# Start-up of layer 0: order of the input loads, tensor-engine warm-up, and the first token-tile turns and weight splits

A Trainium2 kernel in raw Bass, reviewed for correctness before it was run.

## The reference

~~~python
import math
import jax
import jax.numpy as jnp
from jax import lax
import numpy as np
D_MODEL = 1024
BATCH = 1
SEQ = 256
DEPTH = 2
MEM_LEN = 256
ROPE_THETA = 500000.0
ROPE_FRAC = 4
LN_EPS = 1e-5
NEG_INF = -1e30
DEEPNORM_ALPHA = (2 * DEPTH) ** 0.25
DEEPNORM_BETA = (8 * DEPTH) ** -0.25
A_HEADS = 4
A_QK_DIM = D_MODEL // 32
A_V_DIM = 2 * A_QK_DIM
A_QBLK = 128
B_HEADS = 6
B_HEAD_DIM = D_MODEL // 16
B_GROUPS = ((128, 1), (512, 4), (2048, 16))
C_HEADS = 4
C_K_DIM = 3 * D_MODEL // 64
C_V_DIM = 3 * D_MODEL // 32
C_GATE_RANK = 16
C_GATE_TAU = 16.0
C_CHUNK = 16
IN_SPLITS = (
    A_HEADS * 2 * A_QK_DIM, A_HEADS * 2 * A_QK_DIM, A_HEADS * A_V_DIM,
    B_HEADS * B_HEAD_DIM, B_HEADS * B_HEAD_DIM, B_HEADS * B_HEAD_DIM,
    C_HEADS * C_K_DIM, C_HEADS * C_K_DIM, C_HEADS * C_V_DIM, C_HEADS * C_V_DIM,
    C_GATE_RANK,
)
IN_BOUNDS = tuple(int(c) for c in np.cumsum((0,) + IN_SPLITS))
IN_COLS = IN_BOUNDS[-1]
VALUE_SLOTS = (2, 5, 8)
XA_HEADS = 4
XA_HEAD_DIM = D_MODEL // XA_HEADS
F_DENSE = ((8 * D_MODEL // 3 + 127) // 128) * 128
N_EXPERTS = 8
TOP_K = 2
F_MOE = 7 * D_MODEL // 2
N_DENSE = (DEPTH + 1) // 2
N_MOE = DEPTH // 2
kernel_name = 'hybrid_diff_dilated_gla_deepnorm_moe'
def layer_norm(x, g, b):
    xf = x.astype(jnp.float32)
    mu = xf.mean(-1, keepdims=True)
    var = jnp.square(xf - mu).mean(-1, keepdims=True)
    return ((xf - mu) * lax.rsqrt(var + LN_EPS) * g + b).astype(x.dtype)
def rms_norm(x, g):
    xf = x.astype(jnp.float32)
    return (xf * lax.rsqrt(jnp.mean(xf * xf, -1, keepdims=True) + LN_EPS) * g).astype(x.dtype)
def apply_partial_rope(x, positions):
    rot = x.shape[-1] // ROPE_FRAC
    inv_freq = ROPE_THETA ** (-jnp.arange(0, rot, 2, dtype=jnp.float32) / rot)
    ang = positions.astype(jnp.float32)[..., None] * inv_freq
    bshape = ang.shape[:2] + (1,) * (x.ndim - 3) + ang.shape[-1:]
    cos = jnp.cos(ang).reshape(bshape).astype(x.dtype)
    sin = jnp.sin(ang).reshape(bshape).astype(x.dtype)
    x1, x2, xp = x[..., :rot // 2], x[..., rot // 2:rot], x[..., rot:]
    return jnp.concatenate([x1 * cos - x2 * sin, x2 * cos + x1 * sin, xp], axis=-1)
def diff_attention(q, k, v, lam, lam_init, norm_g):
    bsz, seq, heads, _, dqk = q.shape
    nqb = seq // A_QBLK
    scale = dqk ** -0.5
    q_blocks = q.reshape(bsz, nqb, A_QBLK, heads, 2, dqk).transpose(1, 0, 2, 3, 4, 5)
    starts = jnp.arange(nqb, dtype=jnp.int32) * A_QBLK
    kpos = jnp.arange(seq, dtype=jnp.int32)
    def one_block(args):
        qb, start = args
        s = jnp.einsum('bqhmd,bkhmd->bhmqk', qb, k, preferred_element_type=jnp.float32) * scale
        qpos = start + jnp.arange(A_QBLK, dtype=jnp.int32)
        causal = kpos[None, :] <= qpos[:, None]
        p = jax.nn.softmax(jnp.where(causal, s, NEG_INF), axis=-1)
        a = p[:, :, 0] - lam * p[:, :, 1]
        return jnp.einsum('bhqk,bkhd->bqhd', a.astype(v.dtype), v)
    o = lax.map(one_block, (q_blocks, starts))
    o = o.transpose(1, 0, 2, 3, 4).reshape(bsz, seq, heads, v.shape[-1])
    return rms_norm(o, norm_g) * (1.0 - lam_init)
def dilated_group(q, k, v, window, dilation):
    bsz, seq, heads, dh = q.shape
    span = window // dilation
    sub_len = seq // dilation
    nb = -(-sub_len // span)
    pad = nb * span - sub_len
    def to_blocks(t):
        t = t.reshape(bsz, sub_len, dilation, heads, dh).transpose(0, 2, 3, 1, 4)
        t = jnp.pad(t, ((0, 0), (0, 0), (0, 0), (0, pad), (0, 0)))
        return t.reshape(bsz, dilation, heads, nb, span, dh)
    def with_prev(t):
        prev = jnp.pad(t, ((0, 0), (0, 0), (0, 0), (1, 0), (0, 0), (0, 0)))[:, :, :, :-1]
        return jnp.concatenate([prev, t], axis=4)
    qb = to_blocks(q)
    kk = with_prev(to_blocks(k))
    vv = with_prev(to_blocks(v))
    s = jnp.einsum('brhnqd,brhnkd->brhnqk', qb, kk, preferred_element_type=jnp.float32) * dh ** -0.5
    qi = jnp.arange(span)[:, None]
    ki = jnp.arange(2 * span)[None, :]
    dist = qi + span - ki
    band = (dist >= 0) & (dist <= span)
    has_prev = (jnp.arange(nb) > 0)[:, None, None] | (ki >= span)[None]
    valid = band[None] & has_prev
    s = jnp.where(valid, s, NEG_INF)
    m = s.max(-1, keepdims=True)
    p = jnp.exp(s - m)
    l = p.sum(-1, keepdims=True)
    o = jnp.einsum('brhnqk,brhnkd->brhnqd', (p / l).astype(v.dtype), vv)
    lse = (m + jnp.log(l))[..., 0]
    def from_blocks(t):
        t = t.reshape((bsz, dilation, heads, nb * span) + t.shape[5:])[:, :, :, :sub_len]
        t = jnp.moveaxis(t, 3, 1)
        return t.reshape((bsz, seq, heads) + t.shape[4:])
    return from_blocks(o), from_blocks(lse)
def dilated_attention(q, k, v):
    outs, lses = zip(*[dilated_group(q, k, v, w, r) for (w, r) in B_GROUPS])
    wts = jax.nn.softmax(jnp.stack(lses, axis=0), axis=0)
    return jnp.einsum('gbsh,gbshd->bshd', wts.astype(q.dtype), jnp.stack(outs, axis=0))
def gla_chunked(q, k, v, log_a):
    bsz, seq, heads, dk = q.shape
    dv = v.shape[-1]
    n = seq // C_CHUNK
    def to_chunks(t):
        return t.astype(jnp.float32).reshape(bsz, n, C_CHUNK, heads, t.shape[-1]).transpose(0, 3, 1, 2, 4)
    q, k, v, log_a = map(to_chunks, (q, k, v, log_a))
    q = q * dk ** -0.5
    b = jnp.cumsum(log_a, axis=3)
    causal = jnp.tril(jnp.ones((C_CHUNK, C_CHUNK), dtype=bool))
    diff = b[:, :, :, :, None, :] - b[:, :, :, None, :, :]
    decay = jnp.exp(jnp.where(causal[:, :, None], diff, NEG_INF))
    scores = jnp.einsum('bhnid,bhnjd,bhnijd->bhnij', q, k, decay)
    o_intra = jnp.einsum('bhnij,bhnjv->bhniv', scores, v)
    b_last = b[:, :, :, -1]
    u = jnp.einsum('bhncd,bhncv->bhndv', k * jnp.exp(b_last[:, :, :, None] - b), v)
    def step(state, inp):
        g, u_n = inp
        return jnp.exp(g)[..., None] * state + u_n, state
    init = jnp.zeros((bsz, heads, dk, dv), jnp.float32)
    _, s_prev = lax.scan(step, init, (jnp.moveaxis(b_last, 2, 0), jnp.moveaxis(u, 2, 0)))
    s_prev = jnp.moveaxis(s_prev, 0, 2)
    o_inter = jnp.einsum('bhncd,bhndv->bhncv', q * jnp.exp(b), s_prev)
    return (o_intra + o_inter).transpose(0, 2, 3, 1, 4).reshape(bsz, seq, heads, dv)
def hybrid_mixer(x, positions, w_in, lam_q1, lam_k1, lam_q2, lam_k2, lam_init,
                 diff_g, gla_wa2, gla_ba, gla_g, w_out):
    bsz, seq, _ = x.shape
    h = x @ w_in
    qa, ka, va, qb, kb, vb, qc, kc, vc, gc, rc = jnp.split(h, IN_BOUNDS[1:-1], axis=-1)
    qa = apply_partial_rope(qa.reshape(bsz, seq, A_HEADS, 2, A_QK_DIM), positions)
    ka = apply_partial_rope(ka.reshape(bsz, seq, A_HEADS, 2, A_QK_DIM), positions)
    va = va.reshape(bsz, seq, A_HEADS, A_V_DIM)
    f32 = jnp.float32
    lam = (jnp.exp(jnp.sum(lam_q1.astype(f32) * lam_k1.astype(f32)))
           - jnp.exp(jnp.sum(lam_q2.astype(f32) * lam_k2.astype(f32))) + lam_init)
    oa = diff_attention(qa, ka, va, lam, lam_init, diff_g)
    qb = apply_partial_rope(qb.reshape(bsz, seq, B_HEADS, B_HEAD_DIM), positions)
    kb = apply_partial_rope(kb.reshape(bsz, seq, B_HEADS, B_HEAD_DIM), positions)
    vb = vb.reshape(bsz, seq, B_HEADS, B_HEAD_DIM)
    ob = dilated_attention(qb, kb, vb)
    log_a = jax.nn.log_sigmoid((rc @ gla_wa2 + gla_ba).astype(f32)) / C_GATE_TAU
    oc = gla_chunked(qc.reshape(bsz, seq, C_HEADS, C_K_DIM), kc.reshape(bsz, seq, C_HEADS, C_K_DIM),
                     vc.reshape(bsz, seq, C_HEADS, C_V_DIM), log_a.reshape(bsz, seq, C_HEADS, C_K_DIM))
    oc = rms_norm(oc, gla_g).astype(x.dtype) * jax.nn.silu(gc.reshape(bsz, seq, C_HEADS, C_V_DIM))
    o = jnp.concatenate([oa.reshape(bsz, seq, -1), ob.reshape(bsz, seq, -1),
                         oc.reshape(bsz, seq, -1)], axis=-1)
    return o @ w_out
def memory_cross_attention(x, mem, wq, wkv, wo):
    bsz, seq, _ = x.shape
    q = (x @ wq).reshape(bsz, seq, XA_HEADS, XA_HEAD_DIM)
    k, v = jnp.split(mem @ wkv, 2, axis=-1)
    k = k.reshape(bsz, mem.shape[1], XA_HEADS, XA_HEAD_DIM)
    v = v.reshape(bsz, mem.shape[1], XA_HEADS, XA_HEAD_DIM)
    s = jnp.einsum('bqhd,bkhd->bhqk', q, k, preferred_element_type=jnp.float32) * XA_HEAD_DIM ** -0.5
    p = jax.nn.softmax(s, axis=-1)
    o = jnp.einsum('bhqk,bkhd->bqhd', p.astype(v.dtype), v).reshape(bsz, seq, D_MODEL)
    return o @ wo
def swiglu(x, w13, w2):
    gate, up = jnp.split(x @ w13, 2, axis=-1)
    return (jax.nn.silu(gate) * up) @ w2
def moe_swiglu(x, router, w13, w2):
    logits = (x @ router).astype(jnp.float32)
    top_vals, top_idx = lax.top_k(logits, TOP_K)
    top_w = jax.nn.softmax(top_vals, axis=-1)
    gates = jnp.einsum('bsk,bske->bse', top_w, jax.nn.one_hot(top_idx, N_EXPERTS, dtype=jnp.float32))
    out = jnp.zeros_like(x)
    for e in range(N_EXPERTS):
        out = out + gates[..., e:e + 1].astype(x.dtype) * swiglu(x, w13[e], w2[e])
    return out
def setup_inputs(seed: int = 0) -> dict:
    key = jax.random.key(seed)
    ks = jax.random.split(key, 28)
    def nrm(k, shape, scale):
        return jax.random.normal(k, shape, jnp.float32) * scale
    def gain(k, shape):
        return 1.0 + 0.02 * jax.random.normal(k, shape, jnp.float32)
    def bias(k, shape):
        return 0.02 * jax.random.normal(k, shape, jnp.float32)
    col_scale = np.ones((IN_COLS,), np.float32)
    for slot in VALUE_SLOTS:
        col_scale[IN_BOUNDS[slot]:IN_BOUNDS[slot + 1]] = DEEPNORM_BETA
    offset = jax.random.randint(ks[2], (BATCH, 1), 0, 4096, dtype=jnp.int32)
    positions = (offset + jnp.arange(SEQ, dtype=jnp.int32)[None, :]).astype(jnp.int32)
    ds = D_MODEL ** -0.5
    return {
        'x': nrm(ks[0], (BATCH, SEQ, D_MODEL), 1.0),
        'mem': nrm(ks[1], (BATCH, MEM_LEN, D_MODEL), 1.0),
        'positions': positions,
        'w_in': nrm(ks[3], (DEPTH, D_MODEL, IN_COLS), ds) * jnp.asarray(col_scale),
        'lam_q1': nrm(ks[4], (DEPTH, A_QK_DIM), 0.1),
        'lam_k1': nrm(ks[5], (DEPTH, A_QK_DIM), 0.1),
        'lam_q2': nrm(ks[6], (DEPTH, A_QK_DIM), 0.1),
        'lam_k2': nrm(ks[7], (DEPTH, A_QK_DIM), 0.1),
        'diff_norm_g': gain(ks[8], (DEPTH, A_V_DIM)),
        'gla_wa2': nrm(ks[9], (DEPTH, C_GATE_RANK, C_HEADS * C_K_DIM), C_GATE_RANK ** -0.5),
        'gla_ba': nrm(ks[10], (DEPTH, C_HEADS * C_K_DIM), 0.1),
        'gla_norm_g': gain(ks[11], (DEPTH, C_V_DIM)),
        'w_out': nrm(ks[12], (DEPTH, D_MODEL, D_MODEL), ds * DEEPNORM_BETA),
        'ln_mix_g': gain(ks[13], (DEPTH, D_MODEL)),
        'ln_mix_b': bias(ks[14], (DEPTH, D_MODEL)),
        'xa_wq': nrm(ks[15], (DEPTH, D_MODEL, D_MODEL), ds),
        'xa_wkv': jnp.concatenate([nrm(ks[16], (DEPTH, D_MODEL, D_MODEL), ds),
                                   nrm(ks[17], (DEPTH, D_MODEL, D_MODEL), ds * DEEPNORM_BETA)], axis=-1),
        'xa_wo': nrm(ks[18], (DEPTH, D_MODEL, D_MODEL), ds * DEEPNORM_BETA),
        'ln_xa_g': gain(ks[19], (DEPTH, D_MODEL)),
        'ln_xa_b': bias(ks[20], (DEPTH, D_MODEL)),
        'ffd_w13': nrm(ks[21], (N_DENSE, D_MODEL, 2 * F_DENSE), ds * DEEPNORM_BETA),
        'ffd_w2': nrm(ks[22], (N_DENSE, F_DENSE, D_MODEL), F_DENSE ** -0.5 * DEEPNORM_BETA),
        'moe_router': nrm(ks[23], (N_MOE, D_MODEL, N_EXPERTS), ds),
        'moe_w13': nrm(ks[24], (N_MOE, N_EXPERTS, D_MODEL, 2 * F_MOE), ds * DEEPNORM_BETA),
        'moe_w2': nrm(ks[25], (N_MOE, N_EXPERTS, F_MOE, D_MODEL), F_MOE ** -0.5 * DEEPNORM_BETA),
        'ln_ffn_g': gain(ks[26], (DEPTH, D_MODEL)),
        'ln_ffn_b': bias(ks[27], (DEPTH, D_MODEL)),
    }
def reference(x, mem, positions, w_in, lam_q1, lam_k1, lam_q2, lam_k2, diff_norm_g, gla_wa2, gla_ba,
              gla_norm_g, w_out, ln_mix_g, ln_mix_b, xa_wq, xa_wkv, xa_wo, ln_xa_g, ln_xa_b,
              ffd_w13, ffd_w2, moe_router, moe_w13, moe_w2, ln_ffn_g, ln_ffn_b):
    for l in range(DEPTH):
        lam_init = 0.8 - 0.6 * math.exp(-0.3 * l)
        mix = hybrid_mixer(x, positions, w_in[l], lam_q1[l], lam_k1[l], lam_q2[l], lam_k2[l], lam_init,
                           diff_norm_g[l], gla_wa2[l], gla_ba[l], gla_norm_g[l], w_out[l])
        x = layer_norm(DEEPNORM_ALPHA * x + mix, ln_mix_g[l], ln_mix_b[l])
        xa = memory_cross_attention(x, mem, xa_wq[l], xa_wkv[l], xa_wo[l])
        x = layer_norm(DEEPNORM_ALPHA * x + xa, ln_xa_g[l], ln_xa_b[l])
        if l % 2 == 0:
            f = swiglu(x, ffd_w13[l // 2], ffd_w2[l // 2])
        else:
            f = moe_swiglu(x, moe_router[l // 2], moe_w13[l // 2], moe_w2[l // 2])
        x = layer_norm(DEEPNORM_ALPHA * x + f, ln_ffn_g[l], ln_ffn_b[l])
    return x
_drawn_inputs = setup_inputs
def setup_inputs(seed=0):
    import zlib
    import numpy as np
    out = dict(_drawn_inputs(seed))
    spreads = {}
    factors = {'lam_q1': 5.85,
     'lam_k1': 2.85,
     'lam_q2': 8.0,
     'lam_k2': 4.877,
     'diff_norm_g': 23.648,
     'gla_wa2': 2.9,
     'gla_ba': 7.247,
     'gla_norm_g': 21.625}
    for name, (base, spread) in spreads.items():
        noise = np.random.default_rng([zlib.crc32(name.encode()), seed]).standard_normal(out[name].shape)
        drawn = base * np.exp(spread * noise) if base else spread * noise
        out[name] = jnp.asarray(drawn.astype(out[name].dtype))
    for name, factor in factors.items():
        out[name] = (out[name] * factor).astype(out[name].dtype)
    return out
~~~

## The kernel before

This version passed the check below.

Parts that the change does not touch are left out, as marked.

~~~python
import math
from contextlib import ExitStack
import numpy as np
import concourse.bass as bass
from concourse import mybir
F32 = mybir.dt.float32
I32 = mybir.dt.int32
F32R = mybir.dt.float32r
ALU = mybir.AluOpType
ACT = mybir.ActivationFunctionType
AX = mybir.AxisListType.X
P = 128
D = 1024
S = 256
T = S // P
KC = D // P
N = 512
DEPTH = 2
ALPHA = (2 * DEPTH) ** 0.25
EPS = 1e-5
NEG = -1e30
THETA = 500000.0
AH, AQ, AV = 4, 32, 64
BH, BD = 6, 64
CH, CK, CV, CR = 4, 48, 96, 16
TAU = 16.0
XH, XD = 4, 256
A_Q, A_K, A_VAL = 0, 256, 512
B_Q, B_K, B_VAL = 768, 1152, 1536
C_Q, C_K, C_VAL, C_G, C_RANK = 1920, 2112, 2304, 2688, 3072
IN_COLS = 3088
F_DENSE = 2816
NE, F_MOE = 8, 3584
EXTRA = 3
ROPE = 8
RAW_SLOTS = 7
DENSE_SLOTS = 5
SPLIT_SLOTS = 3
HALF = KC * N // 2
IN_P, KV_P, OUT_P, Q_P, O_P = 6, 4, 2, 2, 2
MIX_PANELS = IN_P + KV_P + OUT_P + Q_P + O_P
FFN_CHUNKS = -(-F_DENSE // N)
# ... lines 43 to 45 left out
DENSE_HALVES = [(l, n, g) for l in range(DEPTH) for n in range(L1 if l == 0 else MIX_PANELS)
                for g in range(1 if n == L1 - 1 else 2)]
SPLIT_HALVES = [(l, n, g) for l, n, g in DENSE_HALVES if not IN_P <= n < IN_P + KV_P]
HALF_AT = {name: i for i, name in enumerate(DENSE_HALVES)}
SPLIT_AT = {name: i for i, name in enumerate(SPLIT_HALVES)}
HIGH_SLOTS = 5
LAST_SLOTS = 4
# ... lines 53 to 70 left out
HIGH_HOME = high_homes()
HIGH_BEFORE = {name: max((m for m in SPLIT_HALVES[:i] if HIGH_HOME[m] == HIGH_HOME[name]), default=None)
               for i, name in enumerate(SPLIT_HALVES)}
MOE_PAIRS = F_MOE // N
ITEM_HALVES = 6 * MOE_PAIRS
UNITS = 7
TURNED_AT = [4 * n + 11 for n in range(MOE_PAIRS - 1)] + [35]
GATHERED_AT = [37, 40]
SCATTERED_AT = [4, 5, 10, 11]
ADDED_AT = [7, 8, 13, 14]
EXTRAS_AT = [8, 11, 15, 19, 23]
LEVELS = 7
GSTEPS = LEVELS + 2
MAGIC = 1.5 * 2.0 ** 23
# ... lines 85 to 110 left out
def bass_decoder(nc, a, out):
    ctx = ExitStack()
    with ctx:
        def sb(name, shape, dt=F32):
            return ctx.enter_context(nc.sbuf_tensor(name, shape, dt))
        def sem(name):
            return ctx.enter_context(nc.semaphore(name))
        with ExitStack() as scope:
            ring_r = scope.enter_context(nc.sbuf_tensor("ring_r", [P, RAW_SLOTS, HALF], F32R))
# ... lines 120 to 122 left out
        ln_gb = sb("ln_gb", [P, 2, D])
        square = sb("square", [P, 4, P])
        ident, before, ones, place = (square[:, n, :] for n in range(4))
        rows = sb("rows", [P, ROPE + NE + NE * NE])
        freq = rows[:, 0:ROPE]
# ... lines 128 to 135 left out
        lg = sb("lg", [P, 2, T, NE])
        above = sb("above", [P, 2, T, NE, NE])
        order = sb("order", [P, T, NE])
        oh = sb("oh", [P, 2, T, NE])
# ... lines 140 to 148 left out
        with ExitStack() as scope:
            def sbe(name, shape, dt=F32):
                return scope.enter_context(nc.sbuf_tensor(name, shape, dt))
# ... lines 152 to 166 left out
        with ExitStack() as scope:
            def twin(name, shape):
                return scope.enter_context(nc.sbuf_tensor(name, shape, F32R))
# ... lines 170 to 235 left out
        ps = ctx.enter_context(nc.psum_tensor("ps", [P, 8, N], F32))
        x_in, mem_in = sem("x_in"), sem("mem_in")
        pos_in, const_in = sem("pos_in"), sem("const_in")
        ln_in = sem("ln_in")
# ... lines 240 to 278 left out
        hT_psum = [sem(f"hT_psum{t}") for t in range(T)]
        hT_sb = [sem(f"hT_sb{t}") for t in range(T)]
        w2_ready = sem("w2_ready")
        logit_psum, chosen_ready = sem("logit_psum"), sem("chosen_ready")
        rank2_psum, count_psum = sem("rank2_psum"), sem("count_psum")
        gate_diff, gate_exp = sem("gate_diff"), sem("gate_exp")
        table_ready = sem("table_ready")
        raw_in = [sem(f"raw_in{s}") for s in range(RAW_SLOTS)]
        hi_ready, lo_ready = sem("hi_ready"), sem("lo_ready")
        half_used = sem("half_used")
        he_split, xe_split = sem("he_split"), sem("xe_split")
        sel_ready, back_ready = sem("sel_ready"), sem("back_ready")
        g_taken, he_ready = sem("g_taken"), sem("he_ready")
        misc_ready = [sem(f"misc_ready{b}") for b in range(2)]
        misc_taken = [sem(f"misc_taken{b}") for b in range(2)]
        y_high, y_split = sem("y_high"), sem("y_split")
        scattered = [sem(f"scattered{b}") for b in range(2)]
        added = [sem(f"added{b}") for b in range(2)]
        acc_init = sem("acc_init")
        out_done = sem("out_done")
        last_added, mean_ready = sem("last_added"), sem("mean_ready")
        warm_set = sem("warm_set")
        vstep = sem("vstep")
        sstep = sem("sstep")
        pstep = sem("pstep")
        CONSTS = 14
        POWERS = 3 + 3 * T
        KV_ACT, KV_DVE = 6, 2
        TURN = {"x0": 0, "mem": 1}
        for l in range(DEPTH):
            for n, name in enumerate(("k", "mix", "x1", "q", "xa", "x2", "x3")):
                TURN[name, l] = 2 + 7 * l + n
        def acc_use(l, n):
            return l * L1_ACC + (n if n < IN_P else n - KV_P)
        def w_panel(l, n):
            def cols(w, c0, width=N):
                return w.rearrange("(c p) n -> p c n", p=P)[:, :, c0:c0 + width]
            for w, count in ((a["w_in"][l], IN_P), (a["xa_wkv"][l], KV_P), (a["w_out"][l], OUT_P),
                             (a["xa_wq"][l], Q_P), (a["xa_wo"][l], O_P)):
                if n < count:
                    return cols(w, n * N)
                n -= count
            if n < 2 * FFN_CHUNKS:
                width = min(N, F_DENSE - n // 2 * N)
# ... lines 323 to 355 left out
            j, t = divmod(i, 2)
            return ps[:, 4 + 2 * j, P * t:P * (2 * t + 1)]
        def wait_used(engine, index):
            l, n, g = DENSE_HALVES[index]
            if n == L1 - 1:
                engine.wait_ge(w2_ready, T)
            elif g == 0 or n >= L1 - W2_P:
                own = sum(1 for m, k, c in DENSE_HALVES[:index + 1] if (c == 0 or k >= L1 - W2_P) and k != L1 - 1)
                engine.wait_ge(dense_used, own)
            elif IN_P <= n < IN_P + KV_P:
                engine.wait_ge(kv_psum, 2 * KV_P * l + 2 * (n - IN_P) + 2)
            else:
                u = acc_use(l, n)
                engine.wait_ge(acc_ready[2 * (u % 2) + 1], u // 2 + 1)
        def level_bank(s):
            return 5 if s % 2 else 7
        def cross_bank(t, i):
            return ps[:, 4 + 2 * t + i // 2, i % 2 * S:(i % 2 + 1) * S]
        block = ctx.enter_context(nc.Block())
        @block.sync
        def _(sp):
            sp.dma_start(x[:, :, :], a["x"][0].rearrange("(t p) d -> p t d", p=P)).then_inc(x_in, 16)
            sp.dma_start(square[:, :, :], a["square"]).then_inc(x_in, 16)
            def load_ln(k):
                l, s = divmod(k, 3)
                g, b = (("ln_mix_g", "ln_mix_b"), ("ln_xa_g", "ln_xa_b"), ("ln_ffn_g", "ln_ffn_b"))[s]
                if k:
                    sp.wait_ge(ln_done, T * k)
                for n, w in enumerate((g, b)):
                    sp.dma_start(ln_gb[:, n, :], a[w][l:l + 1, :].to_broadcast([P, D])).then_inc(ln_in, 16)
            def dense(l, n):
                for g in range(1 if n == L1 - 1 else 2):
                    at = HALF_AT[l, n, g]
                    if at >= DENSE_SLOTS:
                        wait_used(sp, at - DENSE_SLOTS)
                    sp.dma_start(raw_half(l, n, g), dense_src(l, n, g)).then_inc(dense_in[at % DENSE_SLOTS], 16)
            for l in range(DEPTH):
                for n in range(L1 if l == 0 else MIX_PANELS):
                    dense(l, n)
                    if l == 0 and n == 1:
                        sp.dma_start(mem_tok, a["mem"][0].rearrange("(t p) d -> p t d", p=P)).then_inc(mem_in, 16)
                    if n == IN_P + KV_P + OUT_P - 1:
                        load_ln(3 * l)
                    if n == MIX_PANELS - 1:
                        load_ln(3 * l + 1)
                    if n == L1 - 1:
                        load_ln(3 * l + 2)
            def item_half(q, i, e):
                if q < 4 * MOE_PAIRS:
                    c0 = (q // 2 % 2) * F_MOE + q // 4 * N
                    r = 4 * (q % 2)
                    src = a["moe_w13"][0, e].rearrange("(c p) n -> p c n", p=P)[:, r:r + 4, c0:c0 + N]
                else:
                    r = 2 * (q - 4 * MOE_PAIRS)
                    src = a["moe_w2"][0, e].rearrange("(c p) n -> p c n", p=P)[:, r:r + 2, :]
                sp.dma_start(half_view(ring, q, RAW_SLOTS), src).then_inc(raw_in[q % RAW_SLOTS], 16)
            def item_halves(i, e, first=0):
                for q in range(first, ITEM_HALVES):
                    sp.wait_ge(lo_ready, ITEM_HALVES * i + (q - RAW_SLOTS + 1))
                    item_half(q, i, e)
            for q in range(RAW_SLOTS - 1):
                if q < DENSE_SLOTS:
                    last = max(i for i in range(len(DENSE_HALVES)) if i % DENSE_SLOTS == q)
                else:
                    last = max(HALF_AT[name] for name in SPLIT_HALVES if HIGH_HOME[name] == "ring")
                wait_used(sp, last)
                item_half(q, 0, 0)
            load_ln(5)
            item_half(RAW_SLOTS - 1, 0, 0)
            item_halves(0, 0, RAW_SLOTS)
            with sp.Fori(1, NE) as i:
                item_halves(i, i)
            sp.wait_ge(table_ready, 1)
            n_items = sp.value_load(table_i[0:1, 0:1], min_val=NE, max_val=NE + EXTRA)
            with sp.If(n_items > NE):
                with sp.Fori(NE, n_items) as i:
                    e = sp.value_load(table_i[0:1, bass.ds(i - (NE - 1), 1)], min_val=0, max_val=NE - 1)
                    item_halves(i, e)
            for t in range(T):
                sp.wait_ge(ln_done, T * 5 + t + 1)
                sp.dma_start(out[0].rearrange("(t p) d -> p t d", p=P)[:, t, :], acc[:, t, :]).then_inc(out_done, 16)
            sp.wait_ge(out_done, 16 * T)
        @block.gpsimd
        def _(pool):
            pool.memset(above[:, 0, :, :, :], 1.0).then_inc(warm_set, 1)
            pool.memset(mhalf[:, :], -0.5).then_inc(pstep, 1)
            pool.memset(cpad[:, :, :, CK:64], 0.0).then_inc(pstep, 1)
# ... lines 443 to 464 left out
        def _(act):
            step = [0]
            def done(ins):
                step[0] += 1
                ins.then_inc(sstep, 1)
                act.wait_ge(sstep, step[0])
            def take(l, n, t, dst, signal):
                u = acc_use(l, n)
                b = 2 * (u % 2) + t
                act.wait_ge(acc_ready[b], u // 2 + 1)
                act.copy(dst, ps[:, b, :]).then_inc(signal, 1)
                act.wait_ge(signal, signal_count[signal.name] + 1)
                signal_count[signal.name] += 1
                act.sem_inc(acc_taken[b], 1)
            signal_count = {h_act.name: 0, q_act.name: 0}
# ... lines 480 to 486 left out
            def turn_split(m, tiles=range(T)):
                for t in tiles:
                    for g in range(2):
                        act.wait_ge(tp_ready[2 * t + g], m + 1)
                        act.copy(x_hi[:, 4 * g:4 * g + 4, t * P:(t + 1) * P],
                                 ps[:, 4 + 2 * t + g, :].rearrange("p (c s) -> p c s", c=4)).then_inc(x_split, 1)
            def split_high(count):
                for _ in range(count):
                    k = dense_splits[0]
                    name = SPLIT_HALVES[k]
                    at = HALF_AT[name]
                    act.wait_ge(dense_in[at % DENSE_SLOTS], 16 * (at // DENSE_SLOTS + 1))
                    if HIGH_BEFORE[name]:
                        wait_used(act, HALF_AT[HIGH_BEFORE[name]])
                    act.copy(high_half(*name), as_high(raw_half(*name), *name)).then_inc(dense_hi, 1)
                    dense_splits[0] += 1
            def take_piece(l, i):
                act.wait_ge(kv_psum, 2 * KV_P * l + i + 1)
                act.copy(piece_out(i), ps[:, piece_bank(i), :]).then_inc(kv_act, 1)
            for n, (dst, src) in enumerate((
                (pos_i[:, :], a["positions"][0].rearrange("(t p) -> p t", p=P)),
                (rows[:, :], a["rows"]),
            )):
                act.dma_start(dst, src, allow_slow_non_contiguous=(n == 0)).then_inc(pos_in, 16)
            turn_split(TURN["x0"], (0,))
            def high(q, i, first=False):
                act.wait_ge(raw_in[q % RAW_SLOTS], 96 * i + 16 * (q // RAW_SLOTS + 1))
                if not first:
                    act.wait_ge(half_used, ITEM_HALVES * i + (q + 1))
                act.copy(w_hi[:, q % SPLIT_SLOTS, :], ring[:, q % RAW_SLOTS, :]).then_inc(hi_ready, 1)
            split_high(2)
            turn_split(TURN["x0"], (1,))
            split_high(2)
            for dst, src in (
                (mask_a[:, :, :], a["mask_a"]), (mask_b[:, :, :], a["mask_b"]), (level[:, :, :], a["level"]),
                (lamv[:, :, 0, :], a["lam_q1"].unsqueeze(0).to_broadcast([P, DEPTH, AQ])),
                (lamv[:, :, 1, :], a["lam_k1"].unsqueeze(0).to_broadcast([P, DEPTH, AQ])),
                (lamv[:, :, 2, :], a["lam_q2"].unsqueeze(0).to_broadcast([P, DEPTH, AQ])),
                (lamv[:, :, 3, :], a["lam_k2"].unsqueeze(0).to_broadcast([P, DEPTH, AQ])),
                (g_a[:, :, :], a["diff_norm_g"].unsqueeze(0).to_broadcast([P, DEPTH, AV])),
                (g_c[:, :, :], a["gla_norm_g"].unsqueeze(0).to_broadcast([P, DEPTH, CV])),
                (ba[:, :, :], a["gla_ba"].unsqueeze(0).to_broadcast([P, DEPTH, CH * CK])),
                (wa2[:, :, :], a["gla_wa2"].rearrange("l r n -> r l n")),
                (w_router[:, :, :], a["moe_router"][0].rearrange("(c p) e -> p c e", p=P)),
            ):
                act.dma_start(dst, src).then_inc(const_in, 16)
            for l in range(DEPTH):
                act.dma_start(w_rank[:, l, :, :], a["w_in"][l].rearrange("(c p) n -> p c n", p=P)[:, :, C_RANK:])\
                    .then_inc(const_in, 16)
            act.wait_ge(angles, 1)
            act.activation(trig[:, :, :, :], angr[:, :, :, :], ACT.Sin).then_inc(trig_ready, 1)
            for l in range(DEPTH):
                for n in range(IN_P):
                    take(l, n, 0, h[:, 0, n * N:(n + 1) * N], h_act)
                    if l == 1 and n == 0:
                        turn_split(TURN["x3", l - 1], (1,))
                    if n == 1:
                        split_high(4)
                    if 2 <= n < IN_P - 2:
                        split_high(2)
                    if l == 0 and n == 1:
                        turn(TURN["mem"], memT)
# ... lines 549 to 607 left out
                act.activation(h[:, :, C_G:C_RANK], h[:, :, C_G:C_RANK], ACT.Silu).then_inc(gate_silu, 1)
                split_high(1)
                take_piece(l, 5)
                act.wait_ge(level_ready, (GSTEPS - 1) * l + 4)
                split_high(1)
                take_piece(l, 6)
                act.wait_ge(level_scores, GSTEPS * (l + 1))
# ... lines 615 to 620 left out
                act.wait_ge(level_ready, (GSTEPS - 1) * (l + 1))
                split_high(1)
                turn(TURN["k", l], kT)
                turn_split(TURN["mix", l])
                take_piece(l, 7)
                split_high(2)
                turn_split(TURN["x1", l], (0,))
                split_high(3)
                def cross_exps(t):
                    act.wait_ge(xmax_ready, T * l + t + 1)
# ... lines 631 to 643 left out
                turn(TURN["q", l], xT, (0,))
                split_high(2)
                cross_exps(0)
                split_high(1)
                cross_turned(0)
                turn(TURN["q", l], xT, (1,))
                split_high(1)
                turn_split(TURN["xa", l], (0,))
                cross_exps(1)
                cross_turned(1)
                turn_split(TURN["xa", l], (1,))
                if l == 0:
                    split_high(1)
                    turn_split(TURN["x2", l], (0,))
                    split_high(3)
                else:
                    act.wait_ge(xo_ready, T * (l + 1))
                    high(0, 0, first=True)
                    turn(TURN["x2", l], xT, (0,))
                    high(1, 0, first=True)
                    u = acc_use(l, MIX_PANELS - 1)
                    act.wait_ge(acc_ready[2 * (u % 2) + 1], u // 2 + 1)
                    high(2, 0, first=True)
                    turn(TURN["x2", l], xT, (1,))
                if l == 0:
                    for n in range(FFN_CHUNKS + 1):
                        if n < FFN_CHUNKS:
                            w = min(N, F_DENSE - n * N)
                            for t in range(T):
# ... lines 673 to 679 left out
                                if n == 0 and t == 0:
                                    turn_split(TURN["x2", l], (1,))
                            split_high(2)
                        if n >= 1:
                            m = n - 1
# ... lines 685 to 690 left out
                        if n < FFN_CHUNKS:
                            split_high(2)
                    split_high(2 * W2_P - 1 - 2)
                    turn_split(TURN["x3", l], (0,))
                    split_high(2)
            act.wait_ge(gate_diff, 1)
            act.activation(rmx[:, 2, :], rmx[:, 2, :], ACT.Exp).then_inc(gate_exp, 1)
            def misc(j, i, dst, groups, signal):
                q = 2 + j
                b, uses = q % 2, q // 2
                act.wait_ge(misc_ready[b], (uses + 1) if j < 0 else 5 * i + (uses + 1))
                act.copy(dst, ps[:, 6 + b, 0:groups * P].rearrange("p (c s) -> p c s", c=groups)).then_inc(signal, 1)
            def gather_high(i, j, g):
                misc(j + g, i, xe_hi[:, 4 * g:4 * g + 4, :], 4, xe_split)
# ... lines 705 to 711 left out
            def item(i, first=False):
# ... lines 713 to 727 left out
                misc(9, i, backT[:, :].rearrange("p (c s) -> p c s", c=2), 2, misc_taken[1])
            item(0, first=True)
            act.wait_ge(table_ready, 1)
            n_items = act.value_load(table_i[0:1, 0:1], min_val=NE, max_val=NE + EXTRA)
# ... lines 732 to 743 left out
        def _(dve):
# ... lines 745 to 749 left out
            signal_count = {h_dve.name: 0, q_dve.name: 0}
            def take(l, n, t, dst, signal):
                u = acc_use(l, n)
                b = 2 * (u % 2) + t
                dve.wait_ge(acc_ready[b], u // 2 + 1)
                dve.tensor_copy(dst, ps[:, b, :]).then_inc(signal, 1)
                signal_count[signal.name] += 1
                dve.wait_ge(signal, signal_count[signal.name])
                dve.sem_inc(acc_taken[b], 1)
            def turn(m, dst, tiles=range(T)):
# ... lines 760 to 790 left out
            def turn_split(m, tiles=range(T), low_into=None):
                for t in tiles:
                    for g in range(2):
                        x_turns[0] += 1
                        at = (slice(None), slice(4 * g, 4 * g + 4), slice(t * P, (t + 1) * P))
                        dve.wait_ge(x_split, x_turns[0])
                        into = x_lo[at] if low_into is None else low_into[t][:, 4 * g:4 * g + 4, :]
                        dve.tensor_tensor(into, ps[:, 4 + 2 * t + g, :].rearrange("p (c s) -> p c s", c=4),
                                          x_hi[at].bitcast(F32), ALU.subtract).then_inc(tp_taken[2 * t + g], 1)
            def split_low(count):
                for _ in range(count):
                    k = dense_splits[0]
                    name = SPLIT_HALVES[k]
                    dve.wait_ge(dense_hi, k + 1)
                    dve.tensor_tensor(as_high(low_half(*name), *name), as_high(raw_half(*name), *name),
                                      high_half(*name).bitcast(F32), ALU.subtract).then_inc(dense_lo, 1)
                    dense_splits[0] += 1
            def take_piece(l, i):
                dve.wait_ge(kv_psum, 2 * KV_P * l + i + 1)
                dve.tensor_copy(piece_out(i), ps[:, piece_bank(i), :]).then_inc(kv_dve, 1)
            def low(q, i):
                dve.wait_ge(hi_ready, ITEM_HALVES * i + (q + 1))
                dve.tensor_tensor(w_lo[:, q % SPLIT_SLOTS, :], ring[:, q % RAW_SLOTS, :],
                                  w_hi[:, q % SPLIT_SLOTS, :].bitcast(F32), ALU.subtract).then_inc(lo_ready, 1)
            turn_split(TURN["x0"], (0,))
            split_low(2)
            turn_split(TURN["x0"], (1,))
            split_low(2)
            dve.wait_ge(pos_in, 32)
            done(dve.tensor_copy(pos[:, :], pos_i[:, :]))
            done(dve.tensor_tensor(ang[:, 0, :, :], pos[:, :].unsqueeze(2).to_broadcast([P, T, ROPE]),
                                   freq.unsqueeze(1).to_broadcast([P, T, ROPE]), ALU.mult))
            done(dve.tensor_scalar(ang[:, 1, :, :], ang[:, 0, :, :], 1.0 / (2 * math.pi), MAGIC, ALU.mult, ALU.add))
            done(dve.tensor_scalar(ang[:, 1, :, :], ang[:, 1, :, :], MAGIC, None, ALU.subtract))
            af = ang[:, :, :, :].rearrange("p a t f -> p a (t f)")
            for c in PI2:
                done(dve.scalar_tensor_tensor(af[:, 0, :], af[:, 1, :], -c, af[:, 0, :], ALU.mult, ALU.add))
            done(dve.tensor_scalar(angr[:, 0, :, :], ang[:, 0, :, :], math.pi, -math.pi, ALU.min, ALU.max))
            rf = angr[:, :, :, :].rearrange("p a t f -> p a (t f)")
            done(dve.scalar_tensor_tensor(rf[:, 1, :], rf[:, 0, :], -1.0, rf[:, 0, :], ALU.mult, ALU.min))
            done(dve.tensor_scalar(angr[:, 1, :, :], angr[:, 1, :, :], math.pi / 2, None, ALU.add))
            dve.sem_inc(angles, 1)
            def rope(base, heads, width, pairs, stride):
                v = h[:, :, base:base + heads * width].rearrange("p t (h k) -> p t h k", k=width)
                x1, x2 = v[:, :, :, 0:pairs], v[:, :, :, pairs:2 * pairs]
                shape = [P, T, heads, pairs]
                sn, cs = (trig[:, n, :, ::stride].unsqueeze(2).to_broadcast(shape) for n in range(2))
                w = [rt[:, n, :, 0:heads * pairs].rearrange("p t (h k) -> p t h k", k=pairs) for n in range(4)]
                for o, p, q in ((0, x1, cs), (1, x2, sn), (2, x2, cs), (3, x1, sn)):
# ... lines 840 to 846 left out
            for l in range(DEPTH):
                lam_init = 0.8 - 0.6 * math.exp(-0.3 * l)
                for n in range(IN_P):
                    if l == 1 and n == 0:
                        layer_norm(2, x, 1)
                        split_low(1)
                        turn_split(TURN["x3", l - 1], (1,))
                    take(l, n, 1, h[:, 1, n * N:(n + 1) * N], h_dve)
                    if n < IN_P - 2:
                        split_low(2)
                    if l == 0 and n == 1:
                        turn(TURN["mem"], memT)
# ... lines 859 to 882 left out
                def masked_max(u):
                    U = UNITS * l + u
# ... lines 885 to 897 left out
                    if u < 4:
                        w = P * (u % 2 + 1)
                        done(dve.tensor_reduce(nmax[:, u % 2, :], s4[:, u % 2, :, 0:w], AX, ALU.max, negate=True))
                    else:
                        for t in range(T):
                            ins = dve.tensor_reduce(nmax[:, u % 2, t::2], s4[:, u % 2, t::2, 0:P * (t + 1)], AX, ALU.max,
                                                    negate=True)
                        done(ins)
                    dve.sem_inc(max_ready, 1)
# ... lines 907 to 1201 left out
            dve.sem_inc(y_split, 2)
            def misc_low(j, i, hi, lo, split, count):
                b = j % 2
                dve.wait_ge(split, count)
                dve.tensor_tensor(lo, ps[:, 6 + b, :].rearrange("p (c s) -> p c s", c=4), hi.bitcast(F32),
                                  ALU.subtract).then_inc(misc_taken[b], 1)
            def gather_low(i, j, g, count):
                misc_low(j + g, i, xe_hi[:, 4 * g:4 * g + 4, :], xe_lo[:, 4 * g:4 * g + 4, :], xe_split, count)
            for g in range(2):
                gather_low(0, -2, g, g + 1)
# ... lines 1212 to 1255 left out
            def item(i, first=False):
                for q in range(SPLIT_SLOTS if first else 0, ITEM_HALVES):
# ... lines 1258 to 1281 left out
                    if q in GATHERED_AT:
                        g = GATHERED_AT.index(q)
                        gather_low(i, 7, g, 2 * i + (g + 3))
            item(0, first=True)
            n_items = dve.value_load(table_i[0:1, 0:1], min_val=NE, max_val=NE + EXTRA)
            last = dve.value_load(table_i[0:1, 4:5], min_val=NE - 1, max_val=NE + EXTRA - 1)
# ... lines 1288 to 1290 left out
            for part in range(2 * T):
                add_up(last, part, last_banks=True)
            for n in range(2):
                dve.wait_ge(added[n], 2 * last + 2)
# ... lines 1295 to 1301 left out
        def _(pe):
            def turn_tile(m, src, t):
                for g in range(2):
                    b = 2 * t + g
# ... lines 1306 to 1314 left out
            HI_LO = ((0, 0), (1, 0), (0, 1))
# ... lines 1316 to 1323 left out
            STEPS = 24
            def gemm(l, n, tiles=range(T), steps=range(STEPS)):
                u = acc_use(l, n)
                _, _, w = w_panel(l, n).shape
                for t in tiles:
# ... lines 1329 to 1331 left out
                    for step in steps:
# ... lines 1333 to 1341 left out
                        weights = low_half(l, n, g)[:, c, :] if q else high_chunk(l, n, g, c)
                        ins = pe.matmul(ps[:, b, 0:w], lhs, weights, start=(step == 0), stop=(step == STEPS - 1))
                        if t == T - 1 and step == 11:
                            ins.then_inc(dense_used, 1)
                    if steps[-1] == STEPS - 1:
                        ins.then_inc(acc_ready[b], 1)
            def gemm_pair(l, n, t):
                gemm(l, n, (t,))
                gemm(l, n + 1, (t,))
            def piece(l, i, chunks=range(KC)):
                n, t = divmod(i, 2)
                if chunks[0] == 0:
                    if i == 0:
                        pe.wait_ge(acc_taken[1], acc_use(l, 4) // 2 + 1)
                    if i == 1:
                        pe.wait_ge(kv_act, KV_ACT * l + 1)
                    if i == 4:
                        pe.wait_ge(kv_act, KV_ACT * l + 2)
                    if i == 7:
                        pe.wait_ge(dilated_taken, l + 1)
                for k in chunks:
                    g, c = divmod(k, 4)
                    if c == 0 and t == 0:
                        raw_ready(l, IN_P + n, g)
                    ins = pe.matmul(ps[:, piece_bank(i), :], memT[:, k, t * P:(t + 1) * P],
                                    raw_half(l, IN_P + n, g)[:, c, :], start=(k == 0), stop=(k == KC - 1))
                    if k == 3 and t == 1:
                        ins.then_inc(dense_used, 1)
                if chunks[-1] == KC - 1:
                    ins.then_inc(kv_psum, 1)
            pe.wait_ge(warm_set, 1)
            warm = above[:, 0, :, :, :].rearrange("p t e f -> p (t e f)")
            for _ in range(22):
                pe.matmul(ps[:, 0, 0:P], warm, warm, start=True, stop=True)
            pe.wait_ge(x_in, 32)
            for t in range(T):
                turn_tile(TURN["x0"], x, t)
            for l in range(DEPTH):
                if l == 0:
                    turned(TURN["x0"], 0)
                    gemm_pair(l, 0, 0)
                    turned(TURN["x0"], 1)
                else:
                    turned(TURN["x3", l - 1], 0)
                    gemm(l, 0, (0,))
                    gemm(l, 1, (0,), range(20))
                    pe.wait_ge(ln_done, T * 3 * l)
                    turn_tile(TURN["x3", l - 1], x, 1)
                    gemm(l, 1, (0,), range(20, STEPS))
                    turned(TURN["x3", l - 1], 1)
                gemm_pair(l, 0, 1)
                if l == 0:
                    pe.wait_ge(mem_in, 16)
                    for t in range(T):
                        turn_tile(TURN["mem"], mem_tok, t)
                for n in range(2, IN_P):
                    gemm(l, n)
                if l == 0:
                    for t in range(T):
                        turned(TURN["mem"], t)
                    pe.wait_ge(const_in, 16 * CONSTS)
                pe.wait_ge(acc_taken[0], acc_use(l, 4) // 2 + 1)
# ... lines 1404 to 1431 left out
                for t in range(T):
                    ins = pe.matmul(ps[:, 2, t * CH * CK:(t + 1) * CH * CK], rankT[:, t * P:(t + 1) * P], wa2[:, l, :],
                                    start=True, stop=True)
                ins.then_inc(z_psum, 1)
                for b in range(4):
                    pe.wait_ge(tr_sb[b], (2 if b < 3 else 1) * (l + 1))
                def scores(u):
                    pe.wait_ge(score_taken, 4 * (UNITS * l + u)) if u or l else None
                    for i in range(4):
# ... lines 1441 to 1447 left out
                        ins = pe.matmul(score_view(u, i), q[r0:r0 + rn, t * P:(t + 1) * P], k[r0:r0 + rn, 0:w],
                                        start=True, stop=True)
                    ins.then_inc(scores_ready, 1)
                def turn_probs(u):
                    U = UNITS * l + u
# ... lines 1453 to 1533 left out
                for s in range(GSTEPS):
# ... lines 1535 to 1541 left out
                    if s == 0:
                        for pair in range(2):
                            for t in range(T):
                                b = 2 * pair + t
                                at = slice(t * P, (t + 1) * P)
                                for hp in range(2):
                                    r = slice(64 * hp, 64 * hp + 64)
                                    ins = pe.matmul(ps[:, 4 + 2 * hp, b * P:(b + 1) * P], tr[r, 12 + pair, at],
                                                    tr[r, 10 + pair, at], start=True, stop=True)
                    elif s <= LEVELS:
                        for b in range(4):
                            at = slice(b * P, (b + 1) * P)
                            ins = pe.matmul(ps[:, level_bank(s), at], qk[:, s % 2, 1, at], qk[:, s % 2, 0, at],
                                            start=True, stop=True)
                    else:
                        for pair in range(2):
                            for hp in range(2):
                                r = slice(64 * hp, 64 * hp + 64)
                                ins = pe.matmul(ps[:, 4 + 2 * hp, pair * P:(pair + 1) * P], qk[r, s % 2, 1, pair * S:pair * S + P],
                                                qk[r, s % 2, 0, pair * P:(pair + 1) * P], start=True, stop=True)
                    ins.then_inc(level_scores, 1)
                    if s == 0:
# ... lines 1564 to 1738 left out
            pe.matmul(ps[:, 5, NE:2 * NE], before, chosen[:, 1, :], start=True, stop=False)
            pe.matmul(ps[:, 5, NE:2 * NE], ones, chosen[:, 0, :], start=False, stop=True).then_inc(rank2_psum, 1)
            def misc_bank(j, i):
                q = 2 + j
# ... lines 1743 to 1745 left out
                return b
            def gather(i, j, g, count):
                pe.wait_ge(sel_ready, count)
                b = misc_bank(j, i)
                for c in range(4):
# ... lines 1751 to 1763 left out
            pe.matmul(ps[:, 4, 32:32 + NE], ones, chosen[:, 0, :], start=True, stop=False)
            pe.matmul(ps[:, 4, 32:32 + NE], ones, chosen[:, 1, :], start=False, stop=True).then_inc(count_psum, 1)
            pe.sem_inc(half_used, SPLIT_SLOTS)
            def product(q, bank, x_hi, x_lo, c, cols, first, last):
# ... lines 1768 to 1841 left out
_INS = ["x", "mem", "positions", "w_in", "lam_q1", "lam_k1", "lam_q2", "lam_k2", "diff_norm_g", "gla_wa2", "gla_ba",
        "gla_norm_g", "w_out", "ln_mix_g", "ln_mix_b", "xa_wq", "xa_wkv", "xa_wo", "ln_xa_g", "ln_xa_b",
        "ffd_w13", "ffd_w2", "moe_router", "moe_w13", "moe_w2", "ln_ffn_g", "ln_ffn_b"]
def kernel(**inputs):
# ... lines 1846 to 1851 left out
    for name, value in given.items():
        arrays[f"in_{name}_dram"] = value
        args[name] = nc.dram_tensor(f"in_{name}_dram", value.shape, mybir.dt.from_np(value.dtype),
                                    kind="ExternalInput").ap()
    result = nc.dram_tensor("out_0_dram", (1, S, D), F32, kind="ExternalOutput").ap()
# ... lines 1857 to 1860 left out
~~~

## The change

The change shortens the time before the first useful matmul. It loads only token tile 0 and the identity first, then the first two weight panels, and only after those the second token tile and the other three constant squares, which get a semaphore `x_rest` of their own. The tensor engine keeps its clock up with two short warm-up bursts. It then runs panel 0 and half of panel 1 on tile 0 before it turns tile 1. The scalar and vector engines split all four early weight halves before they take the second tile.

~~~diff
--- before.py
+++ after.py
@@ -296,9 +296,9 @@
         added = [sem(f"added{b}") for b in range(2)]
         acc_init = sem("acc_init")
         out_done = sem("out_done")
         last_added, mean_ready = sem("last_added"), sem("mean_ready")
-        warm_set = sem("warm_set")
+        warm_set, x_rest = sem("warm_set"), sem("x_rest")
         vstep = sem("vstep")
         sstep = sem("sstep")
         pstep = sem("pstep")
         CONSTS = 14
@@ -373,10 +373,12 @@
             return ps[:, 4 + 2 * t + i // 2, i % 2 * S:(i % 2 + 1) * S]
         block = ctx.enter_context(nc.Block())
         @block.sync
         def _(sp):
-            sp.dma_start(x[:, :, :], a["x"][0].rearrange("(t p) d -> p t d", p=P)).then_inc(x_in, 16)
-            sp.dma_start(square[:, :, :], a["square"]).then_inc(x_in, 16)
+            def load_x(t, signal):
+                sp.dma_start(x[:, t, :], a["x"][0].rearrange("(t p) d -> p t d", p=P)[:, t, :]).then_inc(signal, 16)
+            load_x(0, x_in)
+            sp.dma_start(square[:, 0, :], a["square"][:, 0, :]).then_inc(x_in, 16)
             def load_ln(k):
                 l, s = divmod(k, 3)
                 g, b = (("ln_mix_g", "ln_mix_b"), ("ln_xa_g", "ln_xa_b"), ("ln_ffn_g", "ln_ffn_b"))[s]
                 if k:
@@ -392,8 +394,10 @@
             for l in range(DEPTH):
                 for n in range(L1 if l == 0 else MIX_PANELS):
                     dense(l, n)
                     if l == 0 and n == 1:
+                        load_x(1, x_rest)
+                        sp.dma_start(square[:, 1:4, :], a["square"][:, 1:4, :]).then_inc(x_rest, 16)
                         sp.dma_start(mem_tok, a["mem"][0].rearrange("(t p) d -> p t d", p=P)).then_inc(mem_in, 16)
                     if n == IN_P + KV_P + OUT_P - 1:
                         load_ln(3 * l)
                     if n == MIX_PANELS - 1:
@@ -513,11 +517,10 @@
                 act.wait_ge(raw_in[q % RAW_SLOTS], 96 * i + 16 * (q // RAW_SLOTS + 1))
                 if not first:
                     act.wait_ge(half_used, ITEM_HALVES * i + (q + 1))
                 act.copy(w_hi[:, q % SPLIT_SLOTS, :], ring[:, q % RAW_SLOTS, :]).then_inc(hi_ready, 1)
-            split_high(2)
+            split_high(4)
             turn_split(TURN["x0"], (1,))
-            split_high(2)
             for dst, src in (
                 (mask_a[:, :, :], a["mask_a"]), (mask_b[:, :, :], a["mask_b"]), (level[:, :, :], a["level"]),
                 (lamv[:, :, 0, :], a["lam_q1"].unsqueeze(0).to_broadcast([P, DEPTH, AQ])),
                 (lamv[:, :, 1, :], a["lam_k1"].unsqueeze(0).to_broadcast([P, DEPTH, AQ])),
@@ -812,11 +815,10 @@
                 dve.wait_ge(hi_ready, ITEM_HALVES * i + (q + 1))
                 dve.tensor_tensor(w_lo[:, q % SPLIT_SLOTS, :], ring[:, q % RAW_SLOTS, :],
                                   w_hi[:, q % SPLIT_SLOTS, :].bitcast(F32), ALU.subtract).then_inc(lo_ready, 1)
             turn_split(TURN["x0"], (0,))
-            split_low(2)
+            split_low(4)
             turn_split(TURN["x0"], (1,))
-            split_low(2)
             dve.wait_ge(pos_in, 32)
             done(dve.tensor_copy(pos[:, :], pos_i[:, :]))
             done(dve.tensor_tensor(ang[:, 0, :, :], pos[:, :].unsqueeze(2).to_broadcast([P, T, ROPE]),
                                    freq.unsqueeze(1).to_broadcast([P, T, ROPE]), ALU.mult))
@@ -1369,18 +1371,24 @@
                         ins.then_inc(dense_used, 1)
                 if chunks[-1] == KC - 1:
                     ins.then_inc(kv_psum, 1)
             pe.wait_ge(warm_set, 1)
-            warm = above[:, 0, :, :, :].rearrange("p t e f -> p (t e f)")
-            for _ in range(22):
-                pe.matmul(ps[:, 0, 0:P], warm, warm, start=True, stop=True)
+            def keep_warm(count):
+                warm = above[:, 0, :, :, :].rearrange("p t e f -> p (t e f)")
+                for _ in range(count):
+                    pe.matmul(ps[:, 0, 0:P], warm, warm, start=True, stop=True)
+            keep_warm(7)
             pe.wait_ge(x_in, 32)
-            for t in range(T):
-                turn_tile(TURN["x0"], x, t)
+            turn_tile(TURN["x0"], x, 0)
+            keep_warm(9)
             for l in range(DEPTH):
                 if l == 0:
                     turned(TURN["x0"], 0)
-                    gemm_pair(l, 0, 0)
+                    gemm(l, 0, (0,))
+                    gemm(l, 1, (0,), range(12))
+                    pe.wait_ge(x_rest, 32)
+                    turn_tile(TURN["x0"], x, 1)
+                    gemm(l, 1, (0,), range(12, STEPS))
                     turned(TURN["x0"], 1)
                 else:
                     turned(TURN["x3", l - 1], 0)
                     gemm(l, 0, (0,))
~~~

## The check

The check is the build for the chip, then a run in the instruction-level simulator with its race detector on. The run must end, and the outputs must be finite and agree with the reference within bounds. The ways it can end:

A. it passes
B. a data race: two accesses to the same memory (SBUF, PSUM or DRAM) that nothing orders, a PSUM bank conflict among them
C. a semaphore race: a wait that different increments can meet, or an increment or clear that is not ordered with a wait and can change what the wait sees
D. deadlock or hang: instructions wait on each other for ever, whether the build finds the cycle, the simulator stops, or the run times out
E. NaN or inf turns up in an output or on the way
F. wrong values: finite, but they differ from the reference by more than the check allows
G. a read of memory that was never written or still holds another tile's data, or an access out of bounds
H. the build refuses the kernel: no space, an operand or instruction that the hardware rules do not allow, or a check of the builder such as low-precision accumulation
I. the chip stops the program with an error

## The review, before the run

**Loads of `x` and `square`.** `x_in` still receives two DMAs, `load_x(0, x_in)` and `square[:, 0, :]`, so `pe.wait_ge(x_in, 32)` needs both in full. `x_rest` likewise gets 16 + 16, and PE waits for 32. No partial count can satisfy either wait. Before the `x_rest` wait, PE reads only `x[:, 0, :]` and `ident` (`square[:, 0, :]`). `before` and `ones` appear on PE only in the routing code, much later.

**Other readers of the late bytes.** After start-up, ACT and DVE pass `turn_split(TURN["x0"], (1,))`. ACT there waits for `tp_ready[2]` and `tp_ready[3]`, which PE raises after `x_rest`. DVE waits for `x_split`, which follows from ACT. Any later DVE read of `x[:, 1, :]` (the first layer norm) or `place` is therefore ordered transitively. The Pool body is only partly shown. A Pool read that relied on `x_in` alone would now race, but its visible work is memsets.

**SP cannot block before `x_rest`.** `dense(0, 0)` and `dense(0, 1)` load halves 0..3. The wait starts at `at >= DENSE_SLOTS` = 5, so these loads issue freely, and `load_x(1, x_rest)` follows. Half 5 waits for `dense_used >= 1`, which needs tile 1, but its load comes after the `x_rest` loads.

**The moved splits.** This is the place that deserves the least trust. ACT now does `split_high(4)` before tile 1. If half 2 or 3 had a `HIGH_BEFORE` entry, ACT would wait for PE to finish an earlier half on tile 1. PE in turn would wait for ACT to take tile 1, which is a cycle. `HIGH_SLOTS = 5` gives four early halves distinct homes, provided the unseen `high_homes` hands out five from the start. The later `split_high(4)` at `n == 1` covers halves 4..7, so half 5 is the first to reuse a home. That fits.

`split_low` has no release wait of its own. This fits a low part that replaces the raw half, whose slot is guarded by `wait_used` on SP. Both engines split the same total as before, so `dense_splits` stays in step.

**Engine cycle check.**
- PE: turn 0, panel 0 (halves 0 and 1), panel 1 steps 0..11 (half 2), `x_rest`, turn 1, steps 12..23 (half 3).
- ACT: take tile 0, four highs, take tile 1.
- DVE: low parts of tile 0, four lows, low parts of tile 1.
- Each wait points to earlier work, so there is no cycle.

**Split accumulation.** Step 11 ends the first half's 12 products, as the `dense_used` increment at `step == 11` shows. `gemm(l, 1, (0,), range(12))` has t = 0, so it does not touch `dense_used`. Its last step is 11, so it does not touch `acc_ready` either. The second call raises `acc_ready[2]` once. `start` and `stop` depend on the absolute step. Layer 1 already splits a gemm the same way at step 20.

**PSUM.** Panel 1, tile 0 accumulates in bank 2, while the turn of tile 1 writes banks 6 and 7. The second warm burst writes bank 0 while ACT and DVE read banks 4 and 5. Panel 0 then opens bank 0 on the same engine with `start=True`, and nobody reads bank 0 before `acc_ready[0]`.

**`above`.** It is set by Pool before `warm_set`, and both warm bursts come after that wait. Its later reuse for routing follows far down the PE chain.

**Shapes and build.** `x[:, t, :]` against the rearranged `[:, t, :]` matches the existing output store. The `square` slices have equal shapes and 512-byte or longer rows. One more semaphore is allocated; the hidden list is unlikely to be at the limit.

**Numerics.** The same products are added in the same order in every bank.

Chances: A 0.91, B 0.03, C 0.01, D 0.025, E 0.003, F 0.007, G 0.005, H 0.008, I 0.002.

Forecast: A.

## The result

The version passed the check. It also gave the right result on a Trainium2 chip.

## An earlier try

An earlier version of this change failed with a semaphore race:

~~~text
SemaphoreRace: PE (I-4399) waits for semaphore $100 x_in >= 32, which can be met by SP (I-52) (incremented it to 16), SP (I-53) (incremented it to 32) and also by SP (I-58) (incremented it to 48), SP (I-59) (incremented it to 64): on hardware the wait may pass after either.
~~~

From that version to this one:

~~~diff
--- before.py
+++ after.py
@@ -291,19 +291,19 @@
         g_taken, he_ready = sem("g_taken"), sem("he_ready")
         misc_ready = [sem(f"misc_ready{b}") for b in range(2)]
         misc_taken = [sem(f"misc_taken{b}") for b in range(2)]
         y_high, y_split = sem("y_high"), sem("y_split")
         scattered = [sem(f"scattered{b}") for b in range(2)]
         added = [sem(f"added{b}") for b in range(2)]
         acc_init = sem("acc_init")
         out_done = sem("out_done")
         last_added, mean_ready = sem("last_added"), sem("mean_ready")
-        warm_set = sem("warm_set")
+        warm_set, x_rest = sem("warm_set"), sem("x_rest")
         vstep = sem("vstep")
         sstep = sem("sstep")
         pstep = sem("pstep")
         CONSTS = 14
         POWERS = 3 + 3 * T
         KV_ACT, KV_DVE = 6, 2
         TURN = {"x0": 0, "mem": 1}
         for l in range(DEPTH):
             for n, name in enumerate(("k", "mix", "x1", "q", "xa", "x2", "x3")):
@@ -368,41 +368,41 @@
                 u = acc_use(l, n)
                 engine.wait_ge(acc_ready[2 * (u % 2) + 1], u // 2 + 1)
         def level_bank(s):
             return 5 if s % 2 else 7
         def cross_bank(t, i):
             return ps[:, 4 + 2 * t + i // 2, i % 2 * S:(i % 2 + 1) * S]
         block = ctx.enter_context(nc.Block())
         @block.sync
         def _(sp):
-            def load_x(t):
-                sp.dma_start(x[:, t, :], a["x"][0].rearrange("(t p) d -> p t d", p=P)[:, t, :]).then_inc(x_in, 16)
-            load_x(0)
+            def load_x(t, signal):
+                sp.dma_start(x[:, t, :], a["x"][0].rearrange("(t p) d -> p t d", p=P)[:, t, :]).then_inc(signal, 16)
+            load_x(0, x_in)
             sp.dma_start(square[:, 0, :], a["square"][:, 0, :]).then_inc(x_in, 16)
             def load_ln(k):
                 l, s = divmod(k, 3)
                 g, b = (("ln_mix_g", "ln_mix_b"), ("ln_xa_g", "ln_xa_b"), ("ln_ffn_g", "ln_ffn_b"))[s]
                 if k:
                     sp.wait_ge(ln_done, T * k)
                 for n, w in enumerate((g, b)):
                     sp.dma_start(ln_gb[:, n, :], a[w][l:l + 1, :].to_broadcast([P, D])).then_inc(ln_in, 16)
             def dense(l, n):
                 for g in range(1 if n == L1 - 1 else 2):
                     at = HALF_AT[l, n, g]
                     if at >= DENSE_SLOTS:
                         wait_used(sp, at - DENSE_SLOTS)
                     sp.dma_start(raw_half(l, n, g), dense_src(l, n, g)).then_inc(dense_in[at % DENSE_SLOTS], 16)
             for l in range(DEPTH):
                 for n in range(L1 if l == 0 else MIX_PANELS):
                     dense(l, n)
                     if l == 0 and n == 1:
-                        load_x(1)
-                        sp.dma_start(square[:, 1:4, :], a["square"][:, 1:4, :]).then_inc(x_in, 16)
+                        load_x(1, x_rest)
+                        sp.dma_start(square[:, 1:4, :], a["square"][:, 1:4, :]).then_inc(x_rest, 16)
                         sp.dma_start(mem_tok, a["mem"][0].rearrange("(t p) d -> p t d", p=P)).then_inc(mem_in, 16)
                     if n == IN_P + KV_P + OUT_P - 1:
                         load_ln(3 * l)
                     if n == MIX_PANELS - 1:
                         load_ln(3 * l + 1)
                     if n == L1 - 1:
                         load_ln(3 * l + 2)
             def item_half(q, i, e):
                 if q < 4 * MOE_PAIRS:
@@ -1379,19 +1379,19 @@
             keep_warm(7)
             pe.wait_ge(x_in, 32)
             turn_tile(TURN["x0"], x, 0)
             keep_warm(9)
             for l in range(DEPTH):
                 if l == 0:
                     turned(TURN["x0"], 0)
                     gemm(l, 0, (0,))
                     gemm(l, 1, (0,), range(12))
-                    pe.wait_ge(x_in, 64)
+                    pe.wait_ge(x_rest, 32)
                     turn_tile(TURN["x0"], x, 1)
                     gemm(l, 1, (0,), range(12, STEPS))
                     turned(TURN["x0"], 1)
                 else:
                     turned(TURN["x3", l - 1], 0)
                     gemm(l, 0, (0,))
                     gemm(l, 1, (0,), range(20))
                     pe.wait_ge(ln_done, T * 3 * l)
                     turn_tile(TURN["x3", l - 1], x, 1)
~~~

## Which parts matter

Each of these was run through the same check:

- the change without its part at lines 1373 to 1382 (from `warm = above[:, 0, :, :, :].rearrange("p t e f -> p (t e f)")`) of the kernel before: failed with a data race ("RaceCondition: Single-core race (core 0) / READ(x) without proper synchronization with prior op WRITE(x) that updates x_rest to 16, but this READ only waited on x_rest >= 0. The prior op is SDMA packets on HWDGE queue of SP (qSPDynamicHW) engines 0,1,2,3,4,5,6,7,8,9,10,11,12,13,14,15 (#6 on engine 0). / Prior Instruction I-58 :  SP DMACopy out=[dt.float32@x_set+1024:[[2048, 128], [1, 1024]]] in=[dt.float32@in_x_dram_set+131072:[[1024, 128], [1, 1024]]] queue=qSPDynamicHW mode=Copy oob_is_err=True cce_op=AluOpType.bypass single_packet=False ant_dge_precoo")

## Why

**Two semaphores instead of one.** The riskiest place is the pair of load groups. `load_x(0, x_in)` and `square[:, 0, :]` add 16 + 16 to `x_in`, and PE waits `pe.wait_ge(x_in, 32)`, the full sum. `load_x(1, x_rest)` and `square[:, 1:4, :]` add 16 + 16 to `x_rest`, and PE waits `pe.wait_ge(x_rest, 32)`, again the full sum. Neither wait can be met by a subset.

The earlier try put all four transfers on `x_in`, with waits for 32 and 64. SP issues the last two without waiting for the first two, so all four can be in flight together. The race detector rejected it: the wait for 32 "can be met by" I-52 and I-53 "and also by" I-58 and I-59. The Trainium skill, page "DMA: Bandwidth & Descriptors", explains why. A transfer's 16 is collected from engines that finish independently, so increments of later transfers can fill up the count before an earlier one has landed. The only differences between that version and the passing one are the new semaphore and its uses, so that pair of versions isolates the cause.

**The wait before tile 1.** Without the PE part, both tiles are turned after `x_in` alone. That run failed: a read of `x` "only waited on x_rest >= 0", against the write at `x_set+1024`. Rows of `x` hold 2048 elements per partition, so offset 1024 is `x[:, 1, :]`. Taking the reader to be the turn of tile 1 is an inference; the message, as far as it is printed, does not name the instruction. That run removes the whole PE hunk, warm-up included, but the message names the missing wait.

**SP's issue order.** Halves 0 to 3 load in trips n = 0 and n = 1, with no wait because `at < DENSE_SLOTS`. The `x_rest` loads follow at once. Half 5, the second half of n = 2, waits for `dense_used >= 1`. PE first gives that in panel 0, at `t == T - 1 and step == 11`, on tile 1. Had the loads been moved to n == 2, SP would stand at half 5 before reaching them. PE would stand earlier in its own program, at the `x_rest` wait, before the tile 1 matmul that raises `dense_used`. That would be a hang (not run).

**The moved splits belong to the PE reorder.** Panel 1 steps 0 to 11 use half 2 and now precede the turn of tile 1. With the old order, ACT would stand at `turn_split(TURN["x0"], (1,))`, before it splits half 2. PE would stand at panel 1, before the turn that raises `tp_ready[2]`. PE would wait for ACT and ACT for PE (not run; the wait inside `gemm` is among the lines left out). `split_high(4)` and `split_low(4)` remove this, and each of the two engines still splits four halves in this stretch.

**Accumulation across the pause.** Panel 1 on tile 0 has u = 1, hence bank 2. The turn of tile 1 writes banks 6 and 7. `start=(step == 0)` and `stop=(step == STEPS - 1)` use the absolute step, so the second call continues the group and raises `acc_ready[2]` once. A step counted from zero in each call would have restarted the sum at step 12 (not run).

**Not settled.** No run left out the ACT or DVE parts. The homes that `high_homes` assigns are not shown. No timing is shown, so whether the start is faster is open.

## On a chip

This version also gave the right result on a Trainium2 chip, but a simulator pass does not show whether the shortened warm-up bursts keep the array at full clock. The Trainium skill, page "TensorE: Matmul & The Clock Gate", says the clock follows a free-running activity window, so that can vary from run to run; no timing is shown.

## The review in hindsight

The forecast was right. The deciding step was the first paragraph: two transfers per semaphore, a wait for the full 32 on each, and "No partial count can satisfy either wait." That is the property the earlier try lacked, and the run without the PE part shows that the `x_rest` wait is needed.

The review did not say what would happen with one shared semaphore, although splitting a load group in two makes that the obvious slip. It named the moved splits as the place of least trust and looked there for a `HIGH_BEFORE` wait. It did not say why the splits had to move. With the old ACT order, half 2 would be split only after tile 1 is taken, while PE now needs half 2 before it turns tile 1. Its list of engine steps contains the facts but does not draw that conclusion.

Its statement that "half 5 is the first to reuse a home" rested on `high_homes`, which it could not see. It marked the five distinct homes as conditional, and no run shown tests them separately.

Its doubt about a Pool read ordered by `x_in` alone was fair. The pass with the race detector on reported no such race.

## What to carry to other kernels

When one load group is split into an early and a late part, give each part its own semaphore and check that every wait equals the count the semaphore reaches only when all increments that can have been issued on it by then have landed. A smaller threshold on a shared semaphore can be met by the later transfers, as the earlier try shows. Then find the readers of the late bytes on each engine and check that each waits on the new semaphore or is ordered after such a wait; the run without the PE part failed for lack of that wait.
